# A change to a kernel

A Trainium2 kernel in Tile for eight cores. Each change is traced through the code before it is run; then its result is given, and at the end why.

## The inputs

From the reference program:

~~~python
D_MODEL = 1024
BATCH = 1
SEQ = 256
DEPTH = 2
HEAD_DIM = 64
FOX_HEADS = 8
SB_HEADS = 8
DIFF_HEADS = 4
DIFF_VDIM = 2 * HEAD_DIM
FOX_WIDTH = FOX_HEADS * HEAD_DIM
SB_WIDTH = SB_HEADS * HEAD_DIM
DIFF_QK_WIDTH = DIFF_HEADS * 2 * HEAD_DIM
DIFF_V_WIDTH = DIFF_HEADS * DIFF_VDIM
BRANCH_WIDTH = 512
N_BRANCHES = 3
Q_BLOCK = 128
FFN_DIM = 3584
N_EXPERTS = 8
TOP_K = 2
RMS_EPS = 1e-6
ALIBI_MAX_BIAS = 8.0
N_DENSE = (DEPTH + 1) // 2
N_MOE = DEPTH // 2
SPLIT_SIZES = (FOX_WIDTH, FOX_WIDTH, FOX_WIDTH, FOX_HEADS,
               SB_WIDTH, SB_WIDTH, SB_WIDTH,
               DIFF_QK_WIDTH, DIFF_QK_WIDTH, DIFF_V_WIDTH,
               N_BRANCHES * D_MODEL)
IN_DIM = sum(SPLIT_SIZES)
kernel_name = 'hybrid_fox_stickbreak_diffattn_moe_block'
_drawn_inputs = setup_float32
def setup_float32(seed: int = 0) -> dict:
    key = jax.random.key(0)
    ks = jax.random.split(key, 20)
    f32 = jnp.float32
    def nrm(k, shape, s):
        return jax.random.normal(k, shape, f32) * s
    return {
        'x': nrm(ks[0], (BATCH, SEQ, D_MODEL), 1.0),
        'c': nrm(ks[1], (BATCH, D_MODEL), 1.0),
        'w_ada': nrm(ks[2], (DEPTH, 2, D_MODEL, 3 * D_MODEL), D_MODEL ** -0.5),
        'b_ada': nrm(ks[3], (DEPTH, 2, 3 * D_MODEL), 0.01),
        'norm_g': 1.0 + nrm(ks[4], (DEPTH, 4, D_MODEL), 0.02),
        'w_in': nrm(ks[5], (DEPTH, D_MODEL, IN_DIM), D_MODEL ** -0.5),
        'fox_f_bias': 2.0 + nrm(ks[6], (DEPTH, FOX_HEADS), 0.5),
        'diff_lambda': nrm(ks[7], (DEPTH, 4, HEAD_DIM), 0.1),
        'diff_subln_g': 1.0 + nrm(ks[8], (DEPTH, DIFF_VDIM), 0.02),
        'w_branch': nrm(ks[9], (DEPTH, N_BRANCHES, BRANCH_WIDTH, D_MODEL), BRANCH_WIDTH ** -0.5),
        'w_out': nrm(ks[10], (DEPTH, D_MODEL, D_MODEL), D_MODEL ** -0.5),
        'ffn_w_gate': nrm(ks[11], (N_DENSE, D_MODEL, FFN_DIM), D_MODEL ** -0.5),
        'ffn_w_up': nrm(ks[12], (N_DENSE, D_MODEL, FFN_DIM), D_MODEL ** -0.5),
        'ffn_w_down': nrm(ks[13], (N_DENSE, FFN_DIM, D_MODEL), FFN_DIM ** -0.5),
        'moe_router': nrm(ks[14], (N_MOE, D_MODEL, N_EXPERTS), D_MODEL ** -0.5),
        'moe_w_gate': nrm(ks[15], (N_MOE, N_EXPERTS, D_MODEL, FFN_DIM), D_MODEL ** -0.5),
        'moe_w_up': nrm(ks[16], (N_MOE, N_EXPERTS, D_MODEL, FFN_DIM), D_MODEL ** -0.5),
        'moe_w_down': nrm(ks[17], (N_MOE, N_EXPERTS, FFN_DIM, D_MODEL), FFN_DIM ** -0.5),
    }
def setup_float32(seed=0):
    import zlib
    import numpy as np
    out = dict(_drawn_inputs(seed))
    spreads = {}
    factors = {}
    for name, (base, spread) in spreads.items():
        noise = np.random.default_rng([zlib.crc32(name.encode()), seed]).standard_normal(out[name].shape)
        drawn = base * np.exp(spread * noise) if base else spread * noise
        out[name] = __import__('jax').numpy.asarray(drawn.astype(out[name].dtype))
    for name, factor in factors.items():
        out[name] = (out[name] * factor).astype(out[name].dtype)
    return out
def setup_inputs():
    return {k: jnp.asarray(v).astype(jnp.bfloat16) for k, v in setup_float32(0).items()}
~~~

## The kernel

This version passes the check below. Parts that the changes do not touch are left out, as marked.

~~~python
import math
from concourse import mybir
import concourse.bass as bass
from concourse.masks import make_identity
BF = mybir.dt.bfloat16
HF = mybir.dt.float16
F32 = mybir.dt.float32
AF = mybir.ActivationFunctionType
OP = mybir.AluOpType
AX = mybir.AxisListType
C8 = ("core_a", "core_b", "hbm")
G = [list(range(8))]
# ... lines 13 to 18 stand in the diff
        "w_ada": (None, None, None, C8),
        "b_ada": (None, None, C8),
        "w_branch": (None, None, None, C8),
        "ffn_w_gate": (None, None, C8),
        "ffn_w_up": (None, None, C8),
        "ffn_w_down": (None, C8, None),
        "moe_w_gate": (None, None, None, C8),
        "moe_w_up": (None, None, None, C8),
        "moe_w_down": (None, None, C8, None),
    }
def kernel(tc, ins, outs):
# ... lines 30 to 35 left out
    def wload(o, i):
        n = 1
        for d in o.shape:
            n *= d
        cost = 2 * n * (2 if o.shape[-1] < 256 else 1) / 330e3
        ins_ = nc.sync.dma_start(out=o, in_=i)
        tot = cost
        for q in range(len(last) - 1, -1, -1):
            if tot + last[q][1] > LIMIT:
                tc.add_manual_dep(ins_.ins, last[q][0].ins.name,
                                  mybir.DependencyInfo(mybir.DependencyClass.Sync, mybir.DependencyReason.DATA), reason="pace")
                break
            tot += last[q][1]
        last.append((ins_, cost))
        return ins_
    def after(a, b):
        tc.add_manual_dep(a.ins, b.ins.name,
                          mybir.DependencyInfo(mybir.DependencyClass.NoSync, mybir.DependencyReason.DATA), reason="order")
    phase = {"load": None, "members": []}
    def act(*a, **k):
        ins_ = nc.scalar.activation(*a, **k)
        if phase["load"] is not None:
            after(ins_, phase["load"])
        phase["members"].append(ins_)
        return ins_
    def act_phase(load):
        ins_ = load()
        for m in phase["members"]:
            after(ins_, m)
        if phase["load"] is not None:
            after(ins_, phase["load"])
        phase["load"] = ins_
        phase["members"] = []
    def exp_phase():
        act_phase(lambda: nc.scalar.preload_act_table_set("natural_log_exp_and_others"))
    with tc.sbuf_pool(name="const", bufs=1) as cp, tc.sbuf_pool(name="wgt", bufs=1) as wp, \
            tc.sbuf_pool(name="act", bufs=1) as ap, tc.sbuf_pool(name="sm", bufs=1) as sp, \
            tc.psum_pool(name="ps", bufs=1) as pp:
        ident = cp.tile([128, 128], HF, name="ident")
        make_identity(nc, ident[:])
        identb = cp.tile([128, 128], BF, name="identb")
        make_identity(nc, identb[:])
        ones = cp.tile([128, 128], HF, name="ones")
        nc.vector.memset(ones[:], 1.0)
        cmask = cp.tile([128, 128], HF, name="cmask")
        nc.vector.memset(cmask[:], 0.0)
        nc.gpsimd.affine_select(out=cmask[:], in_=cmask[:], pattern=[[-1, 128]], compare_op=OP.is_ge, fill=NEG, base=0, channel_multiplier=1)
        smask = cp.tile([128, 128], HF, name="smask")
        nc.vector.memset(smask[:], 0.0)
        nc.gpsimd.affine_select(out=smask[:], in_=smask[:], pattern=[[1, 128]], compare_op=OP.is_gt, fill=NEG, base=0, channel_multiplier=-1)
        smul = cp.tile([128, 128], F32, name="smul")
        nc.vector.memset(smul[:], 1.0)
        nc.gpsimd.affine_select(out=smul[:], in_=smul[:], pattern=[[1, 128]], compare_op=OP.is_gt, fill=0.0, base=0, channel_multiplier=-1)
        ntri = cp.tile([128, 128], F32, name="ntri")
        nc.vector.memset(ntri[:], -1.0)
        nc.gpsimd.affine_select(out=ntri[:], in_=ntri[:], pattern=[[-1, 128]], compare_op=OP.is_ge, fill=0.0, base=0, channel_multiplier=1)
        none = cp.tile([128, 128], F32, name="none")
        nc.vector.memset(none[:], -1.0)
        ctri = cp.tile([128, 128], F32, name="ctri")
        nc.vector.memset(ctri[:], -1.0)
        nc.gpsimd.affine_select(out=ctri[:], in_=ctri[:], pattern=[[1, 128]], compare_op=OP.is_ge, fill=0.0, base=0, channel_multiplier=-1)
        big = cp.tile([128, 384], F32, name="big")
        nc.vector.memset(big[:], 0.0)
        nc.gpsimd.affine_select(out=big[:], in_=big[:], pattern=[[-1, 384]], compare_op=OP.is_ge, fill=NEG, base=128, channel_multiplier=1)
        sl = ap.tile([128, 4, 256], F32, name="sl", tag="oe")
        nc.gpsimd.iota(sl[:, 0, :], pattern=[[1, 256]], base=0, channel_multiplier=0, allow_small_or_imprecise_dtypes=True)
        for h in (3, 2, 1, 0):
            nc.vector.tensor_scalar_mul(sl[:, h, :], sl[:, 0, :], float(2.0 ** (-8.0 * (h + 1) / 4)))
        half = nc.vector.snap(pid_dve % 2)
# ... lines 105 to 110 stand in the diff
        nc.vector.memset(prow[:], 0.0)
        first = nc.scalar.dma_start(out=prow[0:8, :], in_=ins["c"].rearrange("o (k p) -> (o k) p", p=128))
        def slot(nm):
            return wp.tile([128, 12288], BF, name=nm, tag="big", bufs=5)
        wada = {}
        adas = slot("adas")
        def load_ada(l, h):
            t = adas[:, 3072 * (2 * l + h):3072 * (2 * l + h) + 3072].rearrange("p (k f) -> p k f", k=8)
            src = ins["w_ada"][l, h].rearrange("(k p) f -> p k f", p=128)
            for q in range(4):
                wload(t[:, 2 * q:2 * q + 2], src[:, 2 * q:2 * q + 2])
            wada[l, h] = t
        load_ada(0, 0)
        x_sb = ap.tile([128, 2, D], BF, name="x_sb", tag="yr")
        for t in range(2):
            wload(x_sb[:, t], ins["x"][0].rearrange("(t p) d -> p t d", p=128)[:, t])
        nc.scalar.dma_start(out=prow[8:72, :], in_=ins["norm_g"].rearrange("l n (k p) -> (l n k) p", p=128))
        first = nc.scalar.dma_start(out=prow[72:84, :], in_=ins["b_ada"].rearrange("l h (t p) -> (l h t) p", p=128))
        phase["members"].append(first)
        nc.scalar.dma_start(out=prow[84:86, :], in_=ins["diff_subln_g"][:, :])
        exp_phase()
        par = cp.tile([128, 128], F32, name="par")
        ppar = pp.tile([128, 1024], BF, name="ppar", tag="bank5")
        nc.tensor.transpose(ppar[:, 0:8], prow[0:8, :], identb[0:8, 0:8])
        c_sb = cp.tile([128, 8], F32, name="c_sb")
        nc.vector.tensor_copy(c_sb[:], ppar[:, 0:8])
        ppar2 = pp.tile([128, 1024], BF, name="ppar2", tag="bank6")
        nc.tensor.transpose(ppar2[:, 0:128], prow[:], identb[:])
        nc.vector.tensor_copy(par[:], ppar2[:, 0:128])
        gall = par[:, 8:72].rearrange("p (l n k) -> p l n k", l=2, n=4)
        bada = par[:, 72:84].rearrange("p (a t) -> p a t", t=3)
        subgf = par[:, 84:86]
        fb = cp.tile([128, 2], BF, name="fb")
        dlam = cp.tile([128, 2, 4, 64], BF, name="dlam")
# ... lines 145 to 150 stand in the diff
        nc.sync.dma_start(out=xo[:], in_=ins["x"][0, bass.ds(pid_sp * 32, 32), :])
        W = {}
        def load_mixer(l):
            wi = ins["w_in"][l].rearrange("(k p) f -> p k f", p=128)
            hdp = pid_sp // 2
            sl_ = slot(f"mix{l}")
            o = [0]
            def part(n, k):
                o[0] += n
                return sl_[:, o[0] - n:o[0]].rearrange("p (k f) -> p k f", k=k)
# ... lines 161 to 165 left out
            to = part(1024, 1)[:, 0, :]
            tf = part(8, 8)
            for j, b in enumerate([3080, 3592, 4104]):
                for q in range(2):
                    wload(t2[:, 4 * q:4 * q + 4, 128 * j:128 * j + 128], wi[:, 4 * q:4 * q + 4, bass.ds(hdp * 128 + b, 128)])
                if j == 0:
                    wload(tf, wi[:, :, bass.ds(pid_sp + 1536, 1)])
            for j, b in enumerate([0, 1544, 512, 2056, 1024, 2568]):
                wload(t1[:, :, 64 * j:64 * j + 64], wi[:, :, bass.ds(pid_sp * 64 + b, 64)])
            for j in range(3):
                for q in range(2):
                    wload(t3[:, 4 * q:4 * q + 4, 128 * j:128 * j + 128], wi[:, 4 * q:4 * q + 4, bass.ds(pid_sp * 128 + 4616 + 1024 * j, 128)])
            wload(tb[0:64], ins["w_branch"][l, 0].rearrange("(r p) f -> p r f", p=64))
            wload(tb[64:128], ins["w_branch"][l, 1].rearrange("(r p) f -> p r f", p=64))
# ... lines 180 to 186 stand in the diff
            u = usrc.rearrange("(k p) f -> p k f", p=128)
# ... lines 188 to 197 stand in the diff
            load_ada(l, h)
        cs = cp.tile([128, 8], F32, name="cs")
        act(cs[:], c_sb[:], AF.Exp, scale=-1.0)
        nc.vector.tensor_scalar_add(cs[:], cs[:], 1.0)
        nc.vector.reciprocal(cs[:], cs[:])
        nc.vector.tensor_tensor(cs[:], cs[:], c_sb[:], op=OP.mult)
        csil = cp.tile([128, 8, 2], HF, name="csil")
        nc.vector.tensor_copy(csil[:, :, 0], cs[:])
        nc.vector.tensor_tensor(csil[:, :, 1], cs[:], csil[:, :, 0], op=OP.subtract)
# ... lines 207 to 212 left out
        def ada(l, h):
            ps = pp.tile([128, 512], F32, name=f"ada{l}{h}", tag="bank7")
            ada_mm(ps, 0, l, h)
            r = cp.tile([128, 3], F32, name=f"adar{l}{h}")
            nc.vector.tensor_reduce(r[:], ps[:, 0:6].rearrange("p (t a) -> p t a", a=2), axis=AX.X, op=OP.add)
            return r
        def gather(dst, src, pattern, **kw):
            with tc.collective(replica_groups=G, shared_outs=[dst], sems=1) as cc:
                (r,) = cc.sems
                n = cc.remote_dma_broadcast_einops(dst, src, remote_sem=r, **{kw.get("kind", "repeat"): pattern})
                cc.wait_inc(r, n, acquire=[dst])
        ps = ada(0, 0)
        m0 = cp.tile([128, 3], F32, name="m0")
        nc.vector.tensor_tensor(m0[:], ps[:], bada[:, 0, :], op=OP.add)
        M0 = cp.tile([128, 24], F32, name="M0")
        gather(M0[:].rearrange("p (r t) -> p r t", t=3), m0[:], "R p t -> S p R t")
        mods[0, 0] = M0[:]
        def prep(l, h):
            m = mods[l, h]
            A = cp.tile([128, 8], F32, name=f"A{l}{h}")
            nc.vector.tensor_scalar_add(A[:], m[:, 8:16], 1.0)
            nc.vector.tensor_tensor(A[:], A[:], gall[:, l, 2 * h, :], op=OP.mult)
            GG = cp.tile([128, 8], F32, name=f"GG{l}{h}")
            nc.vector.tensor_tensor(GG[:], m[:, 16:24], gall[:, l, 2 * h + 1, :], op=OP.mult)
            return A, m[:, 0:8], GG
# ... lines 238 to 244 stand in the diff
        act(rs0[:], ss[:], AF.Ln, scale=1.0 / D, bias=eps[:])
        act(rs0[:], rs0[:], AF.Exp, scale=-0.5)
        for t in range(2):
            nc.vector.tensor_scalar_mul(xh[:, t, :], x_sb[:, t, :], rs0[:, t:t + 1])
        hT = ap.tile([128, 8, S], HF, name="hT0", tag="hev", bufs=2)
        A, B, _ = mp[0, 0]
        for k in range(8):
            pt = pp.tile([128, 1024], HF, name=f"xt{k}", tag=f"bank{k % 4}")
            for t in range(2):
                nc.tensor.transpose(pt[:, 128 * t:128 * t + 128], xh[:, t, 128 * k:128 * k + 128], ident[:])
            if k % 2 == 0:
                nc.vector.tensor_scalar(hT[:, k, :], pt[:, 0:256], A[:, k:k + 1], B[:, k:k + 1], op0=OP.mult, op1=OP.add)
            else:
                act(hT[:, k, :], pt[:, 0:256], AF.Identity, scale=A[:, k:k + 1], bias=B[:, k:k + 1])
        xT = cp.tile([128, 8, 32], F32, name="xT")
        pt = pp.tile([128, 1024], BF, name="xot", tag="bank4")
        for k in range(8):
            nc.tensor.transpose(pt[:, 32 * k:32 * k + 32], xo[:, 128 * k:128 * k + 128], identb[0:32, 0:32])
        nc.vector.tensor_copy(xT[:].rearrange("p k t -> p (k t)"), pt[:, 0:256])
        nlam = cp.tile([128, 2], F32, name="nlam")
        for l in range(2):
# ... lines 266 to 268 left out
            nc.vector.tensor_tensor(pr[:], dv[:, :, 0, :], dv[:, :, 1, :], op=OP.mult)
            s2 = sp.tile([128, 2], F32, name="s2")
            nc.vector.tensor_reduce(s2[:], pr[:], axis=AX.X, op=OP.add)
            act(s2[:], s2[:], AF.Exp)
            nc.vector.tensor_tensor(nlam[:, l:l + 1], s2[:, 1:2], s2[:, 0:1], op=OP.subtract)
            nc.vector.tensor_scalar_add(nlam[:, l:l + 1], nlam[:, l:l + 1], -lam_init)
        nfb = cp.tile([128, 2], F32, name="nfb")
        nc.vector.tensor_scalar_mul(nfb[:], fb[:], -1.0)
        msm = cp.tile([128, 3, 3], F32, name="msm")
        def later_mods():
            ps = pp.tile([128, 512], F32, name="adas", tag="bank7")
            for i, (l, h) in enumerate([(0, 1), (1, 0), (1, 1)]):
                ada_mm(ps, i, l, h)
            r = cp.tile([128, 9], F32, name="adarr")
            nc.vector.tensor_reduce(r[:], ps[:, 0:18].rearrange("p (t a) -> p t a", a=2), axis=AX.X, op=OP.add)
            nc.vector.tensor_tensor(msm[:].rearrange("p a t -> p (a t)"), r[:], bada[:, 1:4, :].rearrange("p a t -> p (a t)"), op=OP.add)
            MM = cp.tile([128, 8, 9], F32, name="MM")
            gather(MM[:], msm[:].rearrange("p a t -> p (a t)"), "R p t -> S p R t")
            M3 = cp.tile([128, 3, 24], F32, name="M3")
# ... lines 288 to 291 left out
        def rstd_of(src, name):
            sq = sp.tile([128, 8, 32], BF, name="sq", bufs=2)
            act(sq[:], src, AF.Square)
            st = pp.tile([128, 512], F32, name="st", tag="bank7")
            for k in range(8):
                nc.tensor.matmul(st[:, 0:32], ones[:], sq[:, k, :], start=(k == 0), stop=(k == 7))
            r = sp.tile([128, 32], F32, name="rstd")
            act(r[:], st[:, 0:32], AF.Ln, scale=1.0 / D, bias=eps[:])
            act(r[:], r[:], AF.Exp, scale=-0.5)
            return r
        def bk(v):
            return v.unsqueeze(2).broadcast_to([128, 8, 32])
        def bt(v):
            return v.unsqueeze(1).broadcast_to([128, 8, 32])
        def residual(yps, l, h):
            y3 = yps.rearrange("p (k t) -> p k t", t=32)
            yg = sp.tile([128, 8, 32], F32, name="yg")
            r = rstd_of(y3, "y")
# ... lines 310 to 316 stand in the diff
            nc.vector.tensor_tensor(xa[:], xT[:], bk(A[:]), op=OP.mult)
            nc.vector.tensor_tensor(xa[:], xa[:], bt(r[:]), op=OP.mult)
            hm = sp.tile([128, 8, 32], HF, name="hm")
# ... lines 320 to 326 stand in the diff
            return h[:, k, 128 * t:128 * t + 128] if len(h.shape) == 3 else h[:, 4 * t:4 * t + 4, k, :]
        def reduce_y(yacc, l, between=None):
            yb = ap.tile([128, 8, 8, 32], HF, name="yb")
            for i in range(4):
                eng = nc.vector.tensor_copy if i % 2 == 0 else nc.scalar.copy
                eng(yb[:].rearrange("p s k t -> p k s t")[:, 2 * i:2 * i + 2], yacc[i][:].rearrange("p (k s t) -> p k s t", k=2, t=32))
            yr = ap.tile([128, 8, 256], HF, name="yr")
            gather(yr[:], yb[:].rearrange("p s k t -> p s (k t)"), "R p S f -> S p R f", kind="rearrange")
            if between is not None:
                between()
            py = pp.tile([128, 512], F32, name="pyr", tag="bank6")
            for r in range(8):
                nc.tensor.matmul(py[:, 0:256], ident[:], yr[:, r, :], start=(r == 0), stop=(r == 7))
            return py
        def accs():
            return [pp.tile([128, 512], F32, name=f"yacc{i}", tag=f"bank{2 + i}") for i in range(4)]
        def mixer(l, hT):
            t1, t2, tf, t3, tb, tb2, to = W[l]
            lam_init = 0.8 - 0.6 * math.exp(-0.3 * l)
            def proj(lhs, b, name):
                p = pp.tile([128, 512], F32, name=name, tag=f"bank{b}")
                return p
            pd = pp.tile([128, 512], F32, name="pd", tag="bank2")
            for j in range(2):
                for k in range(8):
                    nc.tensor.matmul(pd[:, 256 * j:256 * j + 256], t2[:, k, 128 * j:128 * j + 128], hk(hT, k), start=(k == 0), stop=(k == 7))
            dq = sp.tile([128, 128], HF, name="dq")
            nc.vector.tensor_scalar_mul(dq[:], pd[:, bass.ds(half * 128, 128)], 0.125)
            dk = sp.tile([128, 256], HF, name="dk")
            nc.scalar.copy(dk[:], pd[:, 256:512])
            pq = pp.tile([128, 512], F32, name="pq", tag="bank0")
            for j in range(2):
                for k in range(8):
                    nc.tensor.matmul(pq[:, 256 * j:256 * j + 256], t1[:, k, 128 * j:128 * j + 128], hk(hT, k), start=(k == 0), stop=(k == 7))
            qT = sp.tile([128, 256], HF, name="qT")
            kT = sp.tile([128, 256], HF, name="kT")
            nc.vector.tensor_scalar_mul(qT[:], pq[:, 0:256], 0.125)
            nc.vector.tensor_copy(kT[:], pq[:, 256:512])
            pf = pp.tile([128, 512], F32, name="pf", tag="bank7")
            for t in range(2):
                for k in range(8):
                    nc.tensor.matmul(pf[:, t:t + 1], hkt(hT, k, t), tf[:, k, :], start=(k == 0), stop=(k == 7))
# ... lines 369 to 412 left out
            pde = sp.tile([128, 2, 256], F32, name="pde")
# ... lines 414 to 429 left out
            nc.vector.tensor_tensor(spz[:, 0:128], spz[:, 0:128], smul[:], op=OP.mult)
            nc.vector.tensor_tensor(spz[:, 256:384], spz[:, 256:384], smul[:], op=OP.mult)
            nc.tensor.matmul(pz[:, 0:256], ntri[:], spz[:, 0:256], start=False, stop=False, skip_group_check=True)
            nc.tensor.matmul(pz[:, 128:256], none[:], spz[:, 256:384], start=False, stop=False, skip_group_check=True)
            nc.tensor.matmul(pz[:, 256:384], ntri[:], spz[:, 256:384], start=False, stop=False, skip_group_check=True)
            nc.tensor.matmul(pz[:, 0:128], ident[:], smask[:], start=False, stop=False, skip_group_check=True)
            nc.tensor.matmul(pz[:, 256:384], ident[:], smask[:], start=False, stop=True, skip_group_check=True)
            ae = sp.tile([128, 384], HF, name="ae")
            act(ae[:], pz[:, 0:384], AF.Exp)
            pT = pp.tile([128, 1024], HF, name="pT", tag="bank0")
            nc.tensor.transpose(pT[:, 0:128], pe[:, 0:128], ident[:])
            nc.tensor.transpose(pT[:, 128:256], pe[:, 128:256], ident[:])
            nc.tensor.transpose(pT[:, 256:384], pe[:, 256:384], ident[:])
            nc.tensor.transpose(pT[:, 384:512], pdd[:, 0:128], ident[:])
            nc.tensor.transpose(pT[:, 512:640], pdd[:, 128:256], ident[:])
            eT = sp.tile([128, 640], HF, name="eT")
            nc.vector.tensor_copy(eT[:, 0:384], pT[:, 0:384])
            nc.vector.tensor_copy(eT[:, 384:640], pT[:, 384:640])
            po = pp.tile([128, 512], F32, name="po", tag="bank1")
            nc.tensor.matmul(po[0:64, 0:256], vv[:, 0, 0:64], eT[:, 0:256], start=True, stop=False, skip_group_check=True)
            nc.tensor.matmul(po[0:64, 128:256], vv[:, 1, 0:64], eT[:, 256:384], start=False, stop=True, skip_group_check=True)
            nc.tensor.matmul(po[64:128, 0:256], vv[:, 0, 64:128], ae[:, 0:256], start=True, stop=False, skip_group_check=True)
            nc.tensor.matmul(po[64:128, 128:256], vv[:, 1, 64:128], ae[:, 256:384], start=False, stop=True, skip_group_check=True)
            osl = sp.tile([128, 384], HF, name="osl")
            nc.vector.tensor_copy(osl[:, 0:256], po[:, 0:256])
            pod = pp.tile([128, 512], F32, name="pod", tag="bank2")
# ... lines 456 to 460 left out
            act(dss[:], dss[:], AF.Ln, scale=1.0 / 128, bias=eps[:])
            lastexp = act(dss[:], dss[:], AF.Exp, scale=-0.5)
            odn = sp.tile([128, 128], HF, name="odn")
            nc.vector.tensor_scalar_mul(odn[:], pod[:, 0:128], dss[:])
            pot = pp.tile([128, 1024], HF, name="pot", tag="bank3")
            nc.tensor.transpose(pot[:, 0:128], odn[:], ident[:])
            nc.vector.tensor_scalar(osl[:, 256:384], pot[:, 0:128], subgf[:, l:l + 1], 1.0 - lam_init, op0=OP.mult, op1=OP.mult)
            oe = ap.tile([128, 8, 384], HF, name="oe", tag="oe")
            gather(oe[:], osl[:], "R p f -> S p R f")
            pgs = [pp.tile([128, 512], F32, name="pgA", tag="bank6"), pp.tile([128, 512], F32, name="pgB", tag="bank5")]
            for n in range(3):
# ... lines 472 to 478 stand in the diff
            exp_phase()
            pb0 = pp.tile([128, 512], F32, name="pb0", tag="bank0")
            pb2 = pp.tile([128, 512], F32, name="pb2", tag="bank1")
            for r in range(8):
                nc.tensor.matmul(pb0[:, 0:256], tb[0:64, r, :], oe[0:64, r, 0:256], start=(r == 0), stop=(r == 7))
            pb1 = pp.tile([128, 512], F32, name="pb1", tag="bank4")
            for r in range(8):
# ... lines 486 to 492 stand in the diff
            nc.vector.tensor_tensor(mg[:, 0, :], mg[:, 0, :], mg[:, 1, :], op=OP.add)
            mb_ = sp.tile([128, 256], HF, name="mgb")
            nc.vector.tensor_tensor(mb_[:], mg[:, 0, :], mg[:, 2, :], op=OP.add)
            ya = accs()
            for j in range(8):
                nc.tensor.matmul(ya[j // 2][:, 256 * (j % 2):256 * (j % 2) + 256], to[:, 128 * j:128 * j + 128], mb_[:], start=True, stop=True)
            py = reduce_y(ya, l, later_mods if l == 0 else None)
            residual(py[:, 0:256], l, 0)
        pctri = cp.tile([128, 128], F32, name="pctri")
# ... lines 502 to 575 stand in the diff
        xb = sp.tile([128, 8, 32], BF, name="xb")
        nc.vector.tensor_copy(xb[:], xT[:])
        po = pp.tile([128, 1024], BF, name="pout", tag="bank0")
        for k in range(8):
            q = k // 2
            nc.tensor.transpose(po[32 * q:32 * q + 32, 128 * (k % 2):128 * (k % 2) + 128], xb[:, k, :], identb[:], tile_position=(0, 32 * q))
        ob = sp.tile([128, 256], BF, name="ob")
        nc.vector.tensor_copy(ob[:], po[:, 0:256])
        oall = ap.tile([128, 8, 256], BF, name="oall", tag="hev", bufs=2)
        gather(oall[:], ob[:], "R p f -> S p R f")
# ... lines 586 to 588 left out
~~~

## The check

Each version is built for the chip and then run in the instruction-level simulator with its race detector on. The run must end, and the outputs must be finite and agree with the reference within bounds. A version can fail by a data race, a semaphore race, a deadlock, NaN or inf, wrong values, a read of memory that it has not written, or a refusal by the build. The simulator fills memory that was never written with NaN and refuses most reads of bytes that still belong to an earlier tile. Tile gives a tile its slot at its first write; tiles of one tag take their slots in the order in which the code first writes them, while other ready work may be reordered; a deadlock over slots is found when the kernel is built.

## Change 1, to the kernel above

~~~diff
--- before.py
+++ after.py
@@ -13,6 +13,10 @@
 D = 1024
 S = 256
 NEG = -60000.0
+FT = [0, 128, 256, 320]
+I32 = mybir.dt.int32
+U32 = mybir.dt.uint32
+ET = mybir.EngineType
 def input_shard_spec():
     return {
         "w_out": (None, C8, None),
@@ -105,6 +109,15 @@
         hd = nc.vector.snap(pid_dve // 2)
         mb = cp.tile([128, 256], HF, name="mb")
         nc.vector.tensor_tensor(mb[:], big[:, bass.ds(128 - half * 128, 256)], sl[:].rearrange("p a b -> p (a b)")[:, bass.ds(hd * 256, 256)], op=OP.add)
+        tris = cp.tile([128, 128], HF, name="tris")
+        nc.vector.memset(tris[:], 1.0)
+        nc.gpsimd.affine_select(out=tris[:], in_=tris[:], pattern=[[1, 128]], compare_op=OP.is_gt, fill=0.0, base=0, channel_multiplier=-1)
+        iota = cp.tile([128, 512], HF, name="iota")
+        nc.gpsimd.iota(iota[:], pattern=[[1, 512]], base=1, channel_multiplier=0, allow_small_or_imprecise_dtypes=True)
+        iota8 = cp.tile([128, 8], F32, name="iota8")
+        nc.gpsimd.iota(iota8[:], pattern=[[1, 8]], base=0, channel_multiplier=0, allow_small_or_imprecise_dtypes=True)
+        identf = cp.tile([8, 8], F32, name="identf")
+        nc.vector.tensor_copy(identf[:], ident[0:8, 0:8])
         eps = cp.tile([128, 1], F32, name="eps")
         nc.vector.memset(eps[:], 1e-6)
         prow = cp.tile([128, 128], BF, name="prow")
@@ -145,6 +158,8 @@
         nc.scalar.dma_start(out=dlam[:], in_=ins["diff_lambda"].rearrange("l a b -> (l a b)").unsqueeze(0).broadcast_to([128, 512]).rearrange("p (l a b) -> p l a b", l=2, a=4))
         rout = cp.tile([128, 8, 8], BF, name="rout")
         nc.scalar.dma_start(out=rout[:], in_=ins["moe_router"][0].rearrange("(k p) e -> p k e", p=128))
+        rout32 = cp.tile([128, 8, 8], F32, name="rout32")
+        nc.vector.tensor_copy(rout32[:], rout[:])
         for l in range(2):
             nc.sync.dma_start(out=fb[:, l:l + 1], in_=ins["fox_f_bias"][l, bass.ds(pid_sp, 1)].unsqueeze(0).broadcast_to([128, 1]))
         xo = cp.tile([32, D], BF, name="xo")
@@ -180,7 +195,7 @@
             wload(tb2, ins["w_branch"][l, 2].rearrange("(r p) f -> p r f", p=128))
             wload(to, ins["w_out"][l])
             W[l] = (t1, t2, tf, t3, tb, tb2, to)
-        def load_ffn(gsrc, usrc, dsrc, nm):
+        def load_ffn(gsrc, usrc, dsrc, nm, clear=False):
             sl_ = slot(f"ffn{nm}")
             t = sl_[:, 0:7168].rearrange("p (k j f) -> p k j f", k=8, j=2)
             g = gsrc.rearrange("(k p) f -> p k f", p=128)
@@ -188,10 +203,13 @@
             for q in range(4):
                 wload(t[:, 2 * q:2 * q + 2, 0, :], g[:, 2 * q:2 * q + 2, :])
                 wload(t[:, 2 * q:2 * q + 2, 1, :], u[:, 2 * q:2 * q + 2, :])
-            d = sl_[0:112, 7168:7168 + 4096].rearrange("p (k f) -> p k f", k=4)
-            ds_ = dsrc.rearrange("(k p) f -> p k f", p=112)
-            for q in range(4):
+            d = sl_[:, 7168:7168 + 4096].rearrange("p (k f) -> p k f", k=4)
+            if clear:
+                nc.vector.memset(d[0:64, 3, :], 0.0)
+            ds_ = dsrc[0:384].rearrange("(k p) f -> p k f", p=128)
+            for q in range(3):
                 wload(d[:, q:q + 1, :], ds_[:, q:q + 1, :])
+            wload(d[64:128, 3, :], dsrc[384:448, :])
             return t, d
         load_mixer(0)
         for (l, h) in [(0, 1), (1, 0), (1, 1)]:
@@ -238,7 +256,7 @@
         mp = {(0, 0): prep(0, 0)}
         ss = cp.tile([128, 2], F32, name="ss")
         rs0 = cp.tile([128, 2], F32, name="rs0")
-        junk = ap.tile([128, D], F32, name="junk", tag="cb")
+        junk = ap.tile([128, D], F32, name="junk", tag="P")
         xh = ap.tile([128, 2, D], HF, name="xh", tag="yb")
         for t in range(2):
             act(junk[:], x_sb[:, t, :], AF.Square, accum_out=ss[:, t:t + 1])
@@ -310,7 +328,7 @@
             nc.vector.tensor_tensor(yg[:], y3, bk(mp[l, h][2][:]), op=OP.mult)
             nc.vector.tensor_tensor(yg[:], yg[:], bt(r[:]), op=OP.mult)
             nc.vector.tensor_tensor(xT[:], xT[:], yg[:], op=OP.add)
-        def norm_gather(l, h, f32out=None):
+        def norm_gather(l, h, router=False):
             A, B, _ = mp[l, h]
             r = rstd_of(xT[:], "x")
             xa = sp.tile([128, 8, 32], F32, name="xa")
@@ -320,7 +338,18 @@
             nc.vector.tensor_tensor(hm[:], xa[:], bk(B), op=OP.add)
             ev = ap.tile([128, 8, S], HF, name="hev", tag="hev", bufs=2)
             gather(ev[:].rearrange("p k (r t) -> p k r t", t=32), hm[:], "R p k t -> S p k R t")
-            return ev
+            if not router:
+                return ev
+            hm32 = sp.tile([128, 8, 32], F32, name="hm32", tag="yg")
+            nc.vector.tensor_tensor(hm32[:], xa[:], bk(B), op=OP.add)
+            pl = pp.tile([128, 512], F32, name="pl", tag="bank3")
+            for k in range(8):
+                nc.tensor.matmul(pl[0:8, 0:32], rout32[:, k, :], hm32[:, k, :], start=(k == 0), stop=(k == 7))
+            lgo = sp.tile([8, 32], F32, name="lgo")
+            nc.vector.tensor_copy(lgo[:], pl[0:8, 0:32])
+            lga = sp.tile([8, 8, 32], F32, name="lga")
+            gather(lga[:], lgo[:], "R p t -> S p R t")
+            return ev, lga
         def hk(h, k):
             return h[:, k, :] if len(h.shape) == 3 else h[:, :, k, :]
         def hkt(h, k, t):
@@ -472,7 +501,8 @@
                 dst = pgs[n // 2][:, 256 * (n % 2):256 * (n % 2) + 256]
                 for k in range(8):
                     nc.tensor.matmul(dst, t3[:, k, 128 * n:128 * n + 128], hk(hT, k), start=(k == 0), stop=(k == 7))
-            gs = sp.tile([128, 768], F32, name="gs", bufs=1)
+            gm = ap.tile([128, 1536], F32, name="gm", tag="gm")
+            gs = gm[:, 0:768]
             act_phase(lambda: nc.scalar.preload_act_table(AF.Sigmoid))
             act(gs[:, 0:512], pgs[0][:], AF.Sigmoid)
             act(gs[:, 512:768], pgs[1][:, 0:256], AF.Sigmoid)
@@ -486,7 +516,7 @@
                 nc.tensor.matmul(pb1[:, 0:256], tb[64:128, r, :], oe[64:128, r, 0:256], start=(r == 0), stop=(r == 7))
             for h4 in range(4):
                 nc.tensor.matmul(pb2[:, 0:256], tb2[:, h4, :], oe[:, 2 * h4:2 * h4 + 2, 256:384], start=(h4 == 0), stop=(h4 == 3))
-            mg = sp.tile([128, 3, 256], F32, name="mg", bufs=1)
+            mg = gm[:, 768:1536].rearrange("p (a b) -> p a b", a=3)
             nc.vector.tensor_tensor(mg[:, 0, :], pb0[:, 0:256], gs[:, 0:256], op=OP.mult)
             nc.vector.tensor_tensor(mg[:, 1, :], pb1[:, 0:256], gs[:, 256:512], op=OP.mult)
             nc.vector.tensor_tensor(mg[:, 2, :], pb2[:, 0:256], gs[:, 512:768], op=OP.mult)
@@ -502,74 +532,203 @@
         nc.vector.tensor_scalar_mul(pctri[:], ctri[:], -1.0)
         pone = cp.tile([128, 128], F32, name="pone")
         nc.vector.memset(pone[:], 1.0)
-        ffnw = load_ffn(ins["ffn_w_gate"][0], ins["ffn_w_up"][0], ins["ffn_w_down"][0], "f")
+        ffnw = load_ffn(ins["ffn_w_gate"][0], ins["ffn_w_up"][0], ins["ffn_w_down"][0], "f", clear=True)
         mixer(0, hT)
         load_mixer(1)
-        moew = [load_ffn(ins["moe_w_gate"][0, e], ins["moe_w_up"][0, e], ins["moe_w_down"][0, e], f"m{e}") for e in range(8)]
-        def gateup(hh, wt, comb=None, down=None):
-            at = ap.tile([112, 4, S], HF, name="at", tag="at", bufs=2)
-            for f in range(4):
-                pg = pp.tile([128, 512], F32, name="pgu", tag=f"bank{f % 2}")
-                for j in range(2):
-                    for k in range(8):
-                        nc.tensor.matmul(pg[0:112, 256 * j:256 * j + 256], wt[:, k, j, 112 * f:112 * f + 112], hk(hh, k), start=(k == 0), stop=(k == 7))
-                sg = sp.tile([112, 256], F32, name="sg", bufs=2)
-                act(sg[:], pg[0:112, 0:256], AF.Silu)
-                if comb is not None:
-                    nc.vector.tensor_tensor(sg[:], sg[:], comb, op=OP.mult)
-                nc.vector.tensor_tensor(at[:, f, :], sg[:], pg[0:112, 256:512], op=OP.mult)
-                if down is not None and f > 0:
-                    down(at, f - 1)
-            if down is not None:
-                down(at, 3)
-            return at
+        moew = [load_ffn(ins["moe_w_gate"][0, e], ins["moe_w_up"][0, e], ins["moe_w_down"][0, e], f"m{e}", clear=e == 0) for e in range(8)]
         hh = norm_gather(0, 1)
         act_phase(lambda: nc.scalar.preload_act_table(AF.Silu))
         ya = accs()
-        def down_of(wd, first, final):
-            def down(at, f):
-                for j in range(8):
-                    nc.tensor.matmul(ya[j // 2][:, 256 * (j % 2):256 * (j % 2) + 256], wd[:, f, 128 * j:128 * j + 128], at[:, f, :],
-                                     start=(first and f == 0 and j % 2 == 0), stop=(final and f == 3), skip_group_check=True)
-            return down
-        gateup(hh, ffnw[0], down=down_of(ffnw[1], True, True))
+        at = ap.tile([128, 4, S], HF, name="at", tag="at")
+        wt, wd = ffnw
+        def fdown(f):
+            p0 = 64 if f == 3 else 0
+            for j in range(8):
+                nc.tensor.matmul(ya[j // 2][:, 256 * (j % 2):256 * (j % 2) + 256], wd[p0:128, f, 128 * j:128 * j + 128], at[p0:128, f, :],
+                                 start=(f == 0 and j % 2 == 0), stop=(f == 3), skip_group_check=True)
+        for f in range(4):
+            pg = pp.tile([128, 512], F32, name="pgu", tag=f"bank{f % 2}")
+            for j in range(2):
+                for k in range(8):
+                    nc.tensor.matmul(pg[:, 256 * j:256 * j + 256], wt[:, k, j, FT[f]:FT[f] + 128], hk(hh, k), start=(k == 0), stop=(k == 7))
+            sg = sp.tile([128, 256], F32, name="sg", bufs=2)
+            act(sg[:], pg[:, 0:256], AF.Silu)
+            nc.vector.tensor_tensor(at[:, f, :], sg[:], pg[:, 256:512], op=OP.mult)
+            if f > 0:
+                fdown(f - 1)
+        fdown(3)
         exp_phase()
         py = reduce_y(ya, 0)
         residual(py[:, 0:256], 0, 1)
         hT = norm_gather(1, 0)
         mixer(1, hT)
-        hh = norm_gather(1, 1)
-        pr_ = pp.tile([128, 512], F32, name="prt", tag="bank7")
+        hh, lga = norm_gather(1, 1, router=True)
+        PE, ACT, DVE = nc.tensor, nc.scalar, nc.vector
+        gu = [pp.tile([128, 512], F32, name=f"gu{i}", tag=f"bank{i}") for i in range(2)]
+        sgs = [ap.tile([128, 256], BF, name=f"sgs{i}") for i in range(2)]
+        ats = [ap.tile([128, 256], BF, name=f"ats{i}") for i in range(5)]
+        for i in range(2):
+            nc.vector.memset(gu[i][:], 0.0)
+            nc.vector.memset(sgs[i][:], 0.0)
+            nc.vector.memset(ats[3 + i][:], 0.0)
+        hTok = ap.tile([128, 2, D], HF, name="hTok", tag="yr")
         for t in range(2):
+            ptk = pp.tile([128, 1024], HF, name="ptk", tag=f"bank{6 + t}")
             for k in range(8):
-                nc.tensor.matmul(pr_[:, 8 * t:8 * t + 8], hkt(hh, k, t), rout[:, k, :], start=(k == 0), stop=(k == 7))
+                nc.tensor.transpose(ptk[:, 128 * k:128 * k + 128], hh[:, k, 128 * t:128 * t + 128], ident[:])
+            for q in range(2):
+                (nc.vector.tensor_copy if q == 0 else nc.scalar.copy)(hTok[:, t, 512 * q:512 * q + 512], ptk[:, 512 * q:512 * q + 512])
+        prt = pp.tile([128, 512], F32, name="prt", tag="bank2")
+        lgf = lga[:].rearrange("p r t -> p (r t)")
+        for t in range(2):
+            nc.tensor.transpose(prt[:, 8 * t:8 * t + 8], lgf[:, 128 * t:128 * t + 128], identf[:])
         lg = sp.tile([128, 2, 8], F32, name="lg")
-        nc.vector.tensor_copy(lg[:].rearrange("p a b -> p (a b)"), pr_[:, 0:16])
-        comb = sp.tile([128, 2, 8], HF, name="comb")
+        nc.vector.tensor_copy(lg[:].rearrange("p a b -> p (a b)"), prt[:, 0:16])
+        m8 = sp.tile([128, 2, 8], F32, name="m8")
+        mi = sp.tile([128, 2, 8], U32, name="mi")
         for t in range(2):
-            m8 = sp.tile([128, 8], F32, name="m8")
-            nc.vector.max(m8[:], lg[:, t, :])
-            nm = sp.tile([128, 1], F32, name="nm")
-            nc.vector.tensor_scalar_mul(nm[:], m8[:, 0:1], -1.0)
-            e8 = sp.tile([128, 8], F32, name="e8")
-            act(e8[:], lg[:, t, :], AF.Exp, bias=nm[:])
-            e2 = sp.tile([128, 1], F32, name="e2")
-            act(e2[:], m8[:, 1:2], AF.Exp, bias=nm[:])
-            nc.vector.tensor_scalar_add(e2[:], e2[:], 1.0)
-            nc.vector.reciprocal(e2[:], e2[:])
-            mk = sp.tile([128, 8], F32, name="mk")
-            nc.vector.tensor_scalar(mk[:], lg[:, t, :], m8[:, 1:2], e2[:], op0=OP.is_ge, op1=OP.mult)
-            nc.vector.tensor_tensor(comb[:, t, :], e8[:], mk[:], op=OP.mult)
-        cb = ap.tile([128, 8, 256], HF, name="cb", tag="cb")
+            nc.vector.max(m8[:, t, :], lg[:, t, :])
+            nc.vector.max_index(mi[:, t, :], m8[:, t, :], lg[:, t, :])
+        mf = sp.tile([128, 2, 2], F32, name="mf")
+        nc.vector.tensor_copy(mf[:], mi[:, :, 0:2])
+        iob = iota8[:].unsqueeze(1).broadcast_to([128, 2, 8])
+        isk = [sp.tile([128, 2, 8], HF, name=f"is{a}") for a in range(2)]
+        for a in range(2):
+            nc.vector.tensor_tensor(isk[a][:], iob, mf[:, :, a:a + 1].broadcast_to([128, 2, 8]), op=OP.is_equal)
+        mk = sp.tile([128, 2, 8], HF, name="mk")
+        nc.vector.tensor_tensor(mk[:], isk[0][:], isk[1][:], op=OP.add)
+        pos = pp.tile([128, 512], F32, name="pos", tag="bank3")
+        mk2 = mk[:].rearrange("p a b -> p (a b)")
+        nc.tensor.matmul(pos[:, 16:24], ones[:], mk[:, 0, :], start=True, stop=False, skip_group_check=True)
+        nc.tensor.matmul(pos[:, 16:24], ones[:], mk[:, 1, :], start=False, stop=False, skip_group_check=True)
+        nc.tensor.matmul(pos[:, 0:16], tris[:], mk2, start=False, stop=False, skip_group_check=True)
+        nc.tensor.matmul(pos[:, 8:16], ones[:], mk[:, 0, :], start=False, stop=True, skip_group_check=True)
+        ci = sp.tile([1, 8], I32, name="ci")
+        nc.vector.tensor_scalar_max(ci[:], pos[0:1, 16:24], 1.0)
+        slot1 = sp.tile([128, 2, 8], F32, name="slot1")
+        nc.vector.scalar_tensor_tensor(slot1[:].rearrange("p a b -> p (a b)"), pos[:, 0:16], 1.0, mk2, op0=OP.add, op1=OP.mult)
+        why = "at most 256 tokens choose an expert"
+        _, cnt = nc.values_load_multi_w_load_instructions(ci[0:1, :], engines=[ET.PE, ET.Activation, ET.DVE], min_val=1, max_val=256, skip_runtime_bounds_check_because=why)
+        P = ap.tile([128, 8, 2, 256], BF, name="P", tag="P")
+        def onehot(e):
+            for t in range(2):
+                nc.vector.tensor_scalar(P[:, e, t, :], iota[:, 0:256], slot1[:, t, e:e + 1], None, op0=OP.is_equal)
+        onehot(0)
+        mpe, mac, mdv = [], [], []
         for e in range(8):
-            pc = pp.tile([128, 512], F32, name="pc", tag="bank7")
+            mpe.append(PE.move_shape([PE.shape_register(e)], [[(1, cnt[e])]]))
+            mac.append(ACT.move_shape([ACT.shape_register(e), ACT.shape_register(8 + e)], [[(1, cnt[e])], [(1, cnt[e]), (256, 2)]]))
+            mdv.append(DVE.move_shape([DVE.shape_register(e)], [[(1, cnt[e]), (256, 2)]]))
+        def dmm(e, o, w, r, **k):
+            g = PE.shape_register(e)
+            after(nc.tensor.matmul(o.shape_from_register(g), w, r.shape_from_register(g), skip_group_check=True, **k), mpe[e])
+        hTg = {}
+        def gather_e(e, h_):
+            if h_ == 0:
+                hTg[e] = ap.tile([128, 8, 256], BF, name="hTg", tag="hTg", bufs=2)
+            for q in range(2):
+                gp = pp.tile([128, 512], F32, name="gp", tag=f"bank{6 + q}")
+                k0 = 4 * h_ + 2 * q
+                for c in range(2):
+                    for t in range(2):
+                        dmm(e, gp[:, 256 * c:256 * c + 256], hTok[:, t, 128 * (k0 + c):128 * (k0 + c) + 128], P[:, e, t, :],
+                            start=(c == 0 and t == 0), stop=(t == 1))
+                o = hTg[e][:, k0:k0 + 2, :]
+                i_ = gp[:].rearrange("p (a b) -> p a b", a=2)
+                if q == 0:
+                    g = DVE.shape_register(e)
+                    after(nc.vector.tensor_copy(o.shape_from_register(g), i_.shape_from_register(g)), mdv[e])
+                else:
+                    g = ACT.shape_register(8 + e)
+                    after(nc.scalar.activation(o.shape_from_register(g), i_.shape_from_register(g), AF.Copy), mac[e])
+        gather_e(0, 0)
+        gather_e(0, 1)
+        z2 = sp.tile([128, 2], F32, name="z2")
+        nc.vector.tensor_tensor(z2[:], m8[:, :, 1], m8[:, :, 0], op=OP.subtract)
+        act(z2[:], z2[:], AF.Exp)
+        act_phase(lambda: nc.scalar.preload_act_table(AF.Silu))
+        w12 = sp.tile([128, 2, 2], F32, name="w12")
+        wd_ = sp.tile([128, 2], F32, name="wden")
+        nc.vector.tensor_scalar_add(wd_[:], z2[:], 1.0)
+        nc.vector.reciprocal(w12[:, 0, :], wd_[:])
+        nc.vector.tensor_tensor(w12[:, 1, :], w12[:, 0, :], z2[:], op=OP.mult)
+        ca = sp.tile([128, 16], F32, name="ca")
+        cb = sp.tile([128, 16], F32, name="cbb")
+        nc.vector.memset(ca[:, 0:8], 0.0)
+        nc.vector.memset(cb[:, 0:8], 0.0)
+        nc.vector.tensor_copy(ca[:, 8:16], pos[:, 16:24])
+        nc.vector.tensor_tensor(cb[:, 8:16], ca[:, 8:16], ca[:, 7:15], op=OP.add)
+        nc.vector.tensor_tensor(ca[:, 8:16], cb[:, 8:16], cb[:, 6:14], op=OP.add)
+        nc.vector.tensor_tensor(cb[:, 8:16], ca[:, 8:16], ca[:, 4:12], op=OP.add)
+        oi = sp.tile([1, 8], I32, name="oi")
+        nc.vector.tensor_scalar_min(oi[:], cb[0:1, 7:15], 512.0)
+        _, off = nc.values_load_multi_w_load_instructions(oi[0:1, :], engines=[ET.Activation, ET.DVE], min_val=0, max_val=512, skip_runtime_bounds_check_because="clamped to 512 above")
+        pse = sp.tile([128, 2, 8], F32, name="pse")
+        nc.vector.scalar_tensor_tensor(pse[:], pos[:, 0:16].rearrange("p (a b) -> p a b", a=2), 1.0, cb[:, 7:15].unsqueeze(1).broadcast_to([128, 2, 8]), op0=OP.add, op1=OP.add)
+        ps12 = sp.tile([128, 2, 2], F32, name="ps12")
+        for a in range(2):
+            pm = sp.tile([128, 2, 8], F32, name="pm")
+            nc.vector.tensor_tensor(pm[:], pse[:], isk[a][:], op=OP.mult)
+            nc.vector.tensor_reduce(ps12[:, a, :], pm[:], axis=AX.X, op=OP.add)
+        for e in range(1, 8):
+            onehot(e)
+        Cmb = ap.tile([128, 4, 256], HF, name="Cmb", tag="hev", bufs=2)
+        def combine_matrix():
+            pcs = pp.tile([128, 1024], HF, name="pcs", tag="bank6")
             for t in range(2):
-                nc.tensor.matmul(pc[:, 128 * t:128 * t + 128], comb[:, t, e:e + 1].broadcast_to([128, 128]), ident[:], start=True, stop=True)
-            nc.scalar.copy(cb[:, e, :], pc[:, 0:256])
-        act_phase(lambda: nc.scalar.preload_act_table(AF.Silu))
+                pc = sp.tile([128, 2, 512], HF, name="pc", tag="pde")
+                for a in range(2):
+                    nc.vector.tensor_scalar(pc[:, a, :], iota[:], ps12[:, a, t:t + 1], w12[:, a, t:t + 1], op0=OP.is_equal, op1=OP.mult)
+                nc.vector.tensor_tensor(pc[:, 0, :], pc[:, 0, :], pc[:, 1, :], op=OP.add)
+                for s_ in range(4):
+                    nc.tensor.transpose(pcs[:, 256 * s_ + 128 * t:256 * s_ + 128 * t + 128], pc[:, 0, 128 * s_:128 * s_ + 128], ident[:])
+            nc.scalar.copy(Cmb[:].rearrange("p a b -> p (a b)"), pcs[:])
+        yT = [ap.tile([128, 4, 768], HF, name=f"yT{i}", tag=["oe", "gm"][i]) for i in range(2)]
         ya = accs()
-        for e in range(8):
-            gateup(hh, moew[e][0], comb=cb[0:112, e, :], down=down_of(moew[e][1], e == 0, e == 7))
+        def gateup(e, f):
+            i = (4 * e + f) % 2
+            for j in range(2):
+                for k in range(8):
+                    dmm(e, gu[i][:, 256 * j:256 * j + 256], moew[e][0][:, k, j, FT[f]:FT[f] + 128], hTg[e][:, k, :], start=(k == 0), stop=(k == 7))
+            g = ACT.shape_register(e)
+            after(act(sgs[i][:].shape_from_register(g), gu[i][:, 0:256].shape_from_register(g), AF.Silu), mac[e])
+            p0 = 64 if f == 3 else 0
+            o = ats[3 + e % 2] if f == 3 else ats[f]
+            nc.vector.tensor_tensor(o[p0:128, :], sgs[i][p0:128, :], gu[i][p0:128, 256:512], op=OP.mult)
+        def down(e, f):
+            r = ats[3 + e % 2] if f == 3 else ats[f]
+            for j in range(8):
+                dmm(e, ya[j // 2][:, 256 * (j % 2):256 * (j % 2) + 256], moew[e][1][:, f, 128 * j:128 * j + 128], r[:],
+                    start=(f == 0 and j % 2 == 0), stop=(f == 3))
+            if f == 3:
+                for q in range(4):
+                    o = yT[q // 2][:, 2 * (q % 2):2 * (q % 2) + 2, bass.ds(off[e], 256)]
+                    (nc.vector.tensor_copy if q < 2 else nc.scalar.copy)(o, ya[q][:].rearrange("p (a b) -> p a b", a=2))
+        for q in range(4):
+            nc.vector.memset(ya[q][:], 0.0)
+        for i in range(32):
+            e, f = divmod(i, 4)
+            gateup(e, f)
+            if e < 7 and f in (1, 2):
+                gather_e(e + 1, f - 1)
+            if i == 7:
+                combine_matrix()
+            if i >= 2:
+                down(*divmod(i - 2, 4))
+        down(7, 2)
+        down(7, 3)
+        ya = accs()
+        yS = ap.tile([128, 4, D], HF, name="yS", tag="P")
+        for s_ in range(4):
+            pt = pp.tile([128, 1024], HF, name="yst", tag=f"bank{[0, 1, 6, 7][s_]}")
+            for j in range(8):
+                nc.tensor.transpose(pt[:, 128 * j:128 * j + 128], yT[j // 4][:, j % 4, 128 * s_:128 * s_ + 128], ident[:])
+            for q in range(2):
+                (nc.vector.tensor_copy if q == 0 else nc.scalar.copy)(yS[:, s_, 512 * q:512 * q + 512], pt[:, 512 * q:512 * q + 512])
+        for s_ in range(4):
+            for j in range(8):
+                nc.tensor.matmul(ya[j // 2][:, 256 * (j % 2):256 * (j % 2) + 256], yS[:, s_, 128 * j:128 * j + 128], Cmb[:, s_, :],
+                                 start=(s_ == 0 and j % 2 == 0), stop=(s_ == 3), skip_group_check=True)
         exp_phase()
         py = reduce_y(ya, 1)
         residual(py[:, 0:256], 1, 1)
~~~

### Trace

1. The hunks, in order.
- Constants `FT`, `I32`, `U32`, `ET`.
- New constant tiles `tris`, `iota`, `iota8`, `identf`, and later `rout32`.
- `load_ffn`: the down weights `d` become 128 partitions by 4 chunks. Three chunks are full, the fourth loads rows 64 to 127, and a memset of rows 0 to 63 runs under `clear`.
- `junk` moves to tag "P".
- `norm_gather` gains `router`: `hm32` (tag "yg"), `pl` (bank3), and `lgo` gathered into `lga`.
- `gs` and `mg` become halves of `gm`.
- The dense FFN uses 128-row tiles. The MoE becomes routed: one-hot `P`, registers `cnt` and `off`, dynamic shapes, `hTg`, `gu`, `ats`, `yT`, `Cmb`, `yS`.

2. FFN split. Each core owns 3584/8 = 448 columns. `FT` gives columns 0-127, 128-255, 256-383 and 320-447. The last chunk's rows 0-63 repeat columns 320-383, and its rows 64-127 are columns 384-447. `wload(d[64:128, 3, :], dsrc[384:448, :])` matches the upper half. The dense `fdown` uses `p0 = 64 if f == 3 else 0`, so both operands start at partition 64 and nothing is counted twice. This closes, and it also shows that the dense layer never reads `d[0:64, 3, :]`.

3. MoE down. `dmm(e, ..., moew[e][1][:, f, 128 * j:128 * j + 128], r[:], ...)` has no `p0`. At f=3 the stationary operand is all 128 partitions of chunk 3. The moving operand `ats[3 + e % 2]` has rows 0-63 zeroed by `nc.vector.memset(ats[3 + i][:], 0.0)`, and rows 64-127 written per expert by `o[p0:128, :]`. Arithmetically rows 0-63 contribute zero if the weights are finite. Who writes rows 0-63 of the weights under each tile's own name?

4. Writers of `d[0:64, 3, :]`. The three full loads cover chunks 0 to 2, and the fourth covers partitions 64-127. The only writer of partitions 0-63 of chunk 3 is `if clear: nc.vector.memset(d[0:64, 3, :], 0.0)`. The calls pass `clear=True` for "f" and `clear=e == 0` for the experts. So m0 is cleared, while m1 to m7 have no writer for columns 7168+3072 = 10240 to 11263, partitions 0-63.

5. Slots of tag "big", bufs=5, in first-write order: adas 0, mix0 1, ffnf 2, mix1 3, m0 4, m1 0, m2 1, m3 2, m4 3, m5 4, m6 0, m7 1. For m1 the bytes in question were last written by `adas`, whose four blocks of 3072 fill all 12288 columns. For m3 they are the zeros of ffnf, which explains a clear that the dense layer does not itself need. For m5 they are m0's zeros. The values are therefore finite, and the product with zero activations would be zero. The bytes, however, belong to the earlier tile: m1 never wrote them, and the simulator refuses most reads of bytes that still belong to an earlier tile. At e=1, f=3, reached by `down(*divmod(i - 2, 4))` with i=9, the matmul reads `adas` bytes through m1. Expert 0 (i=5) is clean. No `clear` reaches m1 and no partition slice limits the read, so this stands.

6. Do dynamic shapes avoid that read? `r.shape_from_register(g)` shortens the moving free dimension to `cnt[e]`, at least 1 through `tensor_scalar_max`. The stationary operand `w` passes through unshortened. The read occurs for any routing.

7. Earlier risk: router. `pl[0:8, 0:32]` is a K=128 fp32 product. `lgo` is copied and gathered to [8, 8, 32]. The transposes of [8,128] use `identf` [8,8], giving 8 columns each in `prt`. `pl` and later `pos` share bank3, and `pl` is read by the `lgo` copy before `pos` is written. `hm32` shares "yg" with `residual`, whose last reads precede it. Closed.

8. `pos` accumulation. The first matmul, on 16:24 with start=True, clears the bits of the whole bank. The second adds. The `tris` matmul on 0:16 finds clear bits and overwrites. The last adds to 8:16. The Trainium skill's PSUM page gives exactly this rule, and matmuls complete in program order. Counts land in 16:24, exclusive positions in 0:16. `slot1` is position+1 times the mask, matched against `iota` from base 1, so unchosen tokens (0) match nothing. Closed.

9. Gathers. `gp` writes columns 0..cnt-1 of both halves; c=1 has start False and overwrites on clear bits. The copies read `[(1, cnt), (256, 2)]`, the same columns. `hTg[e]` is read by gateup with the same `cnt`. `P[:, 0]` is written by `onehot(0)` first and the rest before i=1. No unwritten bytes are read.

10. gateup and down beyond `cnt`. `gu`, `sgs` and `ya` are memset before use, so the full 256-column reads of `gu[i][p0:128, 256:512]` and of `ya` into `yT` see the same tile's finite bytes. For `ya`, start at f=0 on even j clears the bank's bits, and odd j overwrites. Closed.

11. `yT` coverage. `off` is the exclusive prefix sum: three shifted adds over 8 entries (shifts 1, 2, 4, with zeros in the first eight columns), then columns 7:15. The counts sum to 512. Expert e writes 256 columns from `off[e]` at most 512, so the end is at most 768, the tile width. Garbage past `cnt` is overwritten by the next expert, in order on one engine per `yT` tile. Columns 0..511 are all written before `yst` reads them. `ps12` carries offset+position+1, matching `iota`. Closed.

12. Tags. `yT` takes "oe" (8*384*2 = 6144 B) and "gm" (1536*4 = 6144 B); [4,768] fp16 is 6144 B. `yS` and `P` are each 8192 B. `pc` fits "pde" at 2048 B. `Cmb` takes the hev slot of layer 1's mixer input, already consumed. `pcs` at bank6 falls after the gathers of i=5 and 6 and before i=9. No slot cycle appears. The SBUF total cannot be formed, since allocations stand in omitted lines.

13. Weighing. The dynamic-shape code traces through. The `clear` flags follow physical slots so that no NaN is present, but ownership by tile is not restored. The read in step 5 happens on every schedule, at expert 1's fourth chunk. The forecast is a refused read of another tile's bytes; the remaining doubt is whether stale finite bytes are tolerated for this operand, in which case the values would be right.

Verdict before the run: it reads memory that it has not written, or goes out of bounds (chance of passing: 19 in 100).

### Result

The version read memory that it had not written, or went out of bounds.

~~~text
concourse.bass_interp.WorkerFailure: Worker process crashed during simulation: 1 (exit code 1), 2 (exit code 1), 3 (exit code 1), 4 (exit code 1), 5 (exit code 1), 6 (exit code 1), 7 (exit code 1), 8 (exit code 1)
Worker 1 raised RuntimeError: Attempt to read data for sbuf tensor ffnm1_814 (id: 99) accessed memory that's potentially conflicting with
- adas_173 (line 127, id: 24)
(The other workers' errors are in this exception's `raised`, and on stderr.)
~~~

## Trying a fix

Step 5 of the trace found this fault: `ffnm1_814` has no writer for partitions 0-63 of chunk 3, and the bytes there belong to `adas_173`. The same slip leaves m2 to m7 uncleared. A repair must write those rows under each tile's own name; `clear=True` does so and keeps the full-height matmul.

~~~diff
--- before.py
+++ after.py
@@ -536,5 +536,5 @@
         mixer(0, hT)
         load_mixer(1)
-        moew = [load_ffn(ins["moe_w_gate"][0, e], ins["moe_w_up"][0, e], ins["moe_w_down"][0, e], f"m{e}", clear=e == 0) for e in range(8)]
+        moew = [load_ffn(ins["moe_w_gate"][0, e], ins["moe_w_up"][0, e], ins["moe_w_down"][0, e], f"m{e}", clear=True) for e in range(8)]
         hh = norm_gather(0, 1)
         act_phase(lambda: nc.scalar.preload_act_table(AF.Silu))
~~~

Every expert's tile now has its 64 missing rows written as zeros before `down` reads them, so no stale byte is left in that operand. No space is added. The new risk is seven more VectorE memsets that wait for slots of tag "big"; each follows the tile's first loads, and ready work may pass it, so a deadlock looks unlikely. A fault in experts 1 to 7 or in the combine could still have been hidden. Chance of passing: 83 in 100.

The patched version passed the check.

The run confirms that clearing rows 0 to 63 of chunk 3 in each expert's tile is enough; the patched version was not run on a chip. The patch cures the fault and keeps the full-height matmul. It gives up the change's sparing use of `clear`: seven more memsets. The try's "A repair must write those rows" is too strong, since a repair may also leave them unread: the other place to mend is `down`, sliced from `p0` at f=3 as in `fdown`; no run tested that, nor the memset of one expert alone.

## Why change 1 failed

The rule comes from the message, which agrees with the check's terms: most reads of bytes that still belong to an earlier tile are refused, and this matmul's read of its weights is one of them. Before the change `d` was `sl_[0:112, 7168:7168 + 4096]`, its four loads filled all 112 partitions of all four chunks, and the matmuls read no others.

On a chip the stale bytes are finite weights (of `w_ada` under m1 and m6, of the mixers under m2, m4 and m7, by the sizes that the printed loads give) or earlier zeros (m3 and m5), and `ats[3 + i]` holds zeros in rows 0 to 63, so each product is zero. The code's arithmetic makes this an objection of the checker only; not run on a chip.

The trace in hindsight. The forecast was right. Steps 4 and 5 decided it, and both hold: the missing writer, and the slot that `adas` held. Step 5's rotation recounts: m1 to 0, m3 to 2, m5 to 4. The result settles the doubt left in step 13, "whether stale finite bytes are tolerated": they are refused. Step 12 holds in "`pcs` at bank6 falls after the gathers of i=5 and 6 and before i=9": gathers run when f is 1 or 2, and `combine_matrix` runs at i=7. The patched version's pass bears out the steps on the routed code, 7 to 11, for the check's inputs. The SBUF total rested on left-out lines; both versions were built, so it fits.

To carry over. When a load is reshaped so that part of a tile is left to a conditional memset, check that every tile of the rotating tag writes, under its own name, all bytes its full-partition matmul reads, or that the read is sliced to the bytes written, even where zero activations would cancel the rest.
